# A change to a kernel

A Trainium2 kernel in Tile. Each change is traced through the code before it is run; then its result is given, and at the end why.

## The inputs

From the reference program:

~~~python
D_MODEL = 2048
BATCH = 1
SEQ = 256
DEPTH = 1
GLA_HEADS = 4
GLA_DK = D_MODEL // 2 // GLA_HEADS
GLA_DV = D_MODEL // GLA_HEADS
GLA_QK_W = GLA_HEADS * GLA_DK
GLA_V_W = GLA_HEADS * GLA_DV
GLA_LOWRANK = 16
GLA_GATE_NORM = 16.0
GLA_CHUNK = 64
DIL_PATTERNS = ((128, 1), (512, 4), (2048, 16))
DIL_SLOTS = 8
DIL_HEAD_DIM = 128
DIL_W = DIL_SLOTS * DIL_HEAD_DIM
DIL_STEPS = 128
DIL_BLOCK = 128
N_DIL_HEADS = len(DIL_PATTERNS) * DIL_SLOTS
REL_BUCKETS = 32
REL_MAX_DIST = 2048
D_FF = -(-8 * D_MODEL // (3 * 256)) * 256
RMS_EPS = 1e-6
NEG_INF = -1e30
D_IN = 2 * GLA_QK_W + 2 * GLA_V_W + GLA_LOWRANK + 3 * len(DIL_PATTERNS) * DIL_W + 2 * D_MODEL
kernel_name = "hybrid_gla_dilated_gated_merge"
_first_inputs = setup_inputs
_narrow_inputs = setup_inputs
~~~

The reference program's inputs, by name, type and shape:

~~~text
x: float32 [1, 256, 2048]
attn_norm: float32 [1, 2048]
w_in: float32 [1, 2048, 19472]
w_gk_up: float32 [1, 16, 1024]
b_gk: float32 [1, 1024]
gla_norm: float32 [1, 512]
b_gate: float32 [1, 4096]
w_branch_gla: float32 [1, 2048, 2048]
w_branch_dil: float32 [1, 1024, 2048]
w_out: float32 [1, 2048, 2048]
ffn_norm: float32 [1, 2048]
w_ffn_in: float32 [1, 2048, 11264]
w_ffn_out: float32 [1, 5632, 2048]
rel_bias: float32 [32, 24]
final_norm: float32 [2048]
~~~

## The kernel

This version passes the check below. Parts that the changes do not touch are left out, as marked.

~~~python
import math
from collections import deque
from contextlib import ExitStack
import concourse.bass as bass
import concourse.tile as tile
from concourse import mybir
from concourse.masks import make_identity
from concourse._compat import with_exitstack
F32 = mybir.dt.float32
F32R = mybir.dt.float32r
AF = mybir.ActivationFunctionType
ALU = mybir.AluOpType
AX = mybir.AxisListType
P = 128
D = 2048
S = 256
FF = 5632
KT = D // P
EPS = 1e-6
DILS = (1, 4, 16)
NEG = -1e30
C_Q, C_K, C_V, C_G, C_LR, C_DIL = 0, 1024, 2048, 4096, 6144, 6160
C_GA = C_DIL + 9 * 1024
C_GB = C_GA + D
class HiLo:
    def __init__(self, tiles):
        self.t = [t.rearrange("p (a w q) -> p a w q", a=2, w=2) for t in tiles]
    def hi(self, j):
        return self.t[j // 2][:, j % 2, 0]
    def lo(self, j):
        return self.t[j // 2][:, j % 2, 1]
    def both(self, j):
        return self.t[j // 2][:, j % 2].rearrange("p w q -> p (w q)")
class Job:
    def __init__(self, kind, w, row0, nkt, col0, ncols, ktu, acts, evac, pre=None, pairs=None):
        self.pairs = pairs
        self.kind, self.w, self.row0, self.nkt = kind, w, row0, nkt
        self.col0, self.ncols, self.ktu = col0, ncols, ktu
        self.acts, self.evac, self.pre = acts, evac, pre or {}
@with_exitstack
def trunk_layer(ctx: ExitStack, tc: tile.TileContext, x, attn_norm, w_in, w_gk_up, b_gk, gla_norm,
                b_gate, w_branch_gla, w_branch_dil, w_out, ffn_norm, w_ffn_in, w_ffn_out, rel_bias,
                final_norm, onehot, out):
    nc = tc.nc
    x, w_in, w_gk_up, out = x[0], w_in[0], w_gk_up[0], out[0]
    w_branch_gla, w_branch_dil, w_out = w_branch_gla[0], w_branch_dil[0], w_out[0]
    w_ffn_in, w_ffn_out = w_ffn_in[0], w_ffn_out[0]
    const = ctx.enter_context(tc.tile_pool(name="const", bufs=1))
    ring = ctx.enter_context(tc.tile_pool(name="ring", bufs=1))
    blk = ctx.enter_context(tc.tile_pool(name="blk", bufs=1))
    psum = ctx.enter_context(tc.tile_pool(name="psum", bufs=1, space=bass.MemoryType.PSUM))
    dram = ctx.enter_context(tc.tile_pool(name="dram", bufs=1, space=bass.MemoryType.DRAM))
    ctx.enter_context(tc.manual_schedule())
    def ps_acc():
        return psum.tile([P, 512], F32, name="acc", tag="acc", bufs=4)
    def ps_a():
        return psum.tile([P, 1024], F32, name="psa", tag="psa", bufs=1)
    def ps_b():
        return psum.tile([P, 512], F32, name="psb", tag="psb", bufs=2)
    def ps_pair(i):
        if i < 2:
            return [ps_acc(), ps_acc()]
        if i == 3:
            return [ps_b(), ps_b()]
        t = ps_a()
        return [t[:, 0:512], t[:, 512:1024]]
    def block(tag, i, dt=F32):
        return blk.tile([P, 1024], dt, name=f"{tag}{i}", tag=f"{tag}{i}", bufs=1)
    def hl_block(tag, i):
        return HiLo([block(tag, j, F32R) for j in (i, i + 1)])
    def split_act(hl, src):
        for i in range(2):
            act(hl.t[i][:, :, 0], src[:, 2 * i:2 * i + 2], AF.Copy)
        for i in range(2):
            nc.vector.tensor_sub(hl.t[i][:, :, 1], src[:, 2 * i:2 * i + 2], hl.t[i][:, :, 0].bitcast(F32))
    NRAW, LA = 3, 4
    SETS = {AF.Ln: "natural_log_exp_and_others", AF.Exp: "natural_log_exp_and_others",
            AF.Silu: "silu_and_others", AF.Sigmoid: "sigmoid_and_others"}
    table = [None]
    def need(func):
        if SETS[func] != table[0]:
            table[0] = SETS[func]
            nc.scalar.preload_act_table_set(table[0])
    def act(o, i, func, **kw):
        if func in SETS:
            need(func)
        nc.scalar.activation(o, i, func, **kw)
    need(AF.Ln)
    grow = const.tile([16, P], F32, name="grow")
    nc.scalar.dma_start(grow, attn_norm[0].rearrange("(a p) -> a p", p=P))
    rows = const.tile([20, P], F32, name="rows")
    for r0, v, n in ((0, ffn_norm[0], 16), (16, gla_norm[0], 4)):
        nc.scalar.dma_start(rows[r0:r0 + n], v.rearrange("(a p) -> a p", p=P))
    xb = []
    units, subs, jobs = [], [], []
    def load_x(tag, i0):
        tiles = []
        for c in range(4):
            t = block(tag, i0 + c).rearrange("p (a f) -> p a f", a=2)
            nc.sync.dma_start(t, x[:, c * 512:(c + 1) * 512].rearrange("(a p) f -> p a f", p=P))
            tiles.append(t)
        return tiles
    ident = const.tile([P, P], F32, name="ident")
    make_identity(nc, ident)
    epst = const.tile([P, 1], F32, name="epst")
    nc.vector.memset(epst, EPS)
    def add(job):
        jobs.append(job)
        job.subs = []
        job.units = []
        u1 = 0
        while u1 < job.nkt:
            u0, k = u1, 2 if not jobs[1:] and u1 < 4 else min(job.ktu, job.nkt - u1)
            u1 += k
            unit = dict(job=job, k0=u0, k=k, raw=None)
            units.append(unit)
            ns = 2 if k * job.ncols > 1024 else 1
            step = -(-k // ns)
            for s0 in range(0, k, step):
                sub = dict(job=job, unit=unit, s0=s0, k0=u0 + s0, k=min(step, k - s0), idx=len(job.subs),
                           first=s0 == 0)
                job.subs.append(sub)
                subs.append(sub)
        for i, s in enumerate(job.subs):
            s["last"] = i == len(job.subs) - 1
    def dma(unit):
        job = unit["job"]
        k, n = unit["k"], job.ncols
        unit["raw"] = ring.tile([P, 2048], F32, name="raw", tag="raw", bufs=NRAW)
        r0 = job.row0 + unit["k0"] * P
        nc.sync.dma_start(unit["raw"][:, :k * n].rearrange("p (a n) -> p a n", a=k),
                          job.w[r0:r0 + k * P, job.col0:job.col0 + n].rearrange("(a p) n -> p a n", p=P))
    def split(sub):
        n, k = sub["job"].ncols, sub["k"]
        src = sub["unit"]["raw"][:, sub["s0"] * n:(sub["s0"] + k) * n]
        if sub["job"] is jobs[-1] and sub["idx"] > LA:
            wh, wl = (block("h", 2 * (sub["idx"] - LA) + i, F32R) for i in range(2))
        else:
            wh = ring.tile([P, 1024], F32R, name="wh", tag="wh", bufs=LA + 1)
            wl = ring.tile([P, 1024], F32R, name="wl", tag="wl", bufs=LA + 1)
        act(wh[:, :k * n], src, AF.Copy)
        nc.vector.tensor_sub(wl[:, :k * n], src, wh[:, :k * n].bitcast(F32))
        sub["w"] = [t[:, :k * n].rearrange("p (a n) -> p a n", a=k) for t in (wh, wl)]
    def mains(sub, only=None, part=None):
        job = sub["job"]
        n = job.ncols
        wh, wl = sub["w"]
        if not hasattr(job, "acc"):
            if job.pairs or job.kind == "G":
                job.banks = [b for i in job.pairs or [0] for b in ps_pair(i)]
                if job.kind == "F":
                    job.acc = [job.banks[j // 2][:, (j % 2) * 256:(j % 2) * 256 + 256] for j in range(n // P)]
                else:
                    job.acc = [b[:, :n] if job.kind == "T" else b for b in job.banks]
            elif n <= 256:
                t = ps_acc()
                job.acc = [t[:, 0:256], t[:, 256:512]]
                job.banks = [t]
            elif job.kind == "F":
                job.banks = [ps_acc(), ps_acc()]
                job.acc = [job.banks[j // 2][:, (j % 2) * 256:(j % 2) * 256 + 256] for j in range(n // P)]
            else:
                job.banks = [ps_acc(), ps_acc()]
                job.acc = [b[:, :n] for b in job.banks]
        per_bank = max(1, len(job.acc) // len(job.banks))
        for kk in range(sub["k"]):
            ki = sub["k0"] + kk
            hl, aj = job.acts(ki)
            hi, lo = hl.hi(aj), hl.lo(aj)
            first, last = ki == 0, ki == job.nkt - 1
            if job.kind == "G":
                for j in range(n // P):
                    nc.tensor.matmul(job.acc[j], wh[:, kk, j * P:(j + 1) * P], hl.both(aj), start=first,
                                     stop=last, skip_group_check=True)
                    nc.tensor.matmul(job.acc[j][:, 0:S], wl[:, kk, j * P:(j + 1) * P], hi, start=False,
                                     stop=last, skip_group_check=True)
                continue
            if job.kind == "F":
                groups = [[(wh[:, kk, j * P:(j + 1) * P], hi), (wh[:, kk, j * P:(j + 1) * P], lo),
                           (wl[:, kk, j * P:(j + 1) * P], hi)] for j in range(n // P)]
            else:
                groups = [[(hi[:, a * P:(a + 1) * P], wh[:, kk]), (hi[:, a * P:(a + 1) * P], wl[:, kk]),
                           (lo[:, a * P:(a + 1) * P], wh[:, kk])] for a in range(2)]
            for j, g in enumerate(groups):
                if only not in (None, j):
                    continue
                for i, (st, mv) in enumerate(g):
                    dst = job.acc[j]
                    if part is not None:
                        dst, mv = job.banks[1 + part][:, 0:S], mv[:, part * S:part * S + S]
                    nc.tensor.matmul(dst, st, mv, start=first and i == 0 and j % per_bank == 0,
                                     stop=last and i == 2, skip_group_check=True)
    queue = deque()
    def advance(n=1):
        for _ in range(n):
            if not queue:
                return
            try:
                next(queue[0][1])
                queue[0][2] ^= 1
            except StopIteration:
                queue.popleft()
                return
    def idle(n):
        for _ in range(2 * n + 1):
            yield
    def push(tag, gen):
        queue.append([tag, gen, 0])
    def drain(tag):
        while any(t == tag for t, _, _ in queue):
            advance()
    def col_rstd(name, ss, n):
        p, w = ss.shape
        v = const.tile([p, w], F32, name=f"v_{name}", tag=f"v_{name}")
        r = const.tile([p, w], F32, name=f"r_{name}", tag=f"r_{name}")
        t = const.tile([p, w], F32, name=f"t_{name}", tag=f"t_{name}")
        nc.vector.tensor_scalar(v, ss, 1.0 / n, EPS, op0=ALU.mult, op1=ALU.add)
        act(t, v, AF.Ln)
        act(r, t, AF.Exp, scale=-0.5)
        nc.vector.tensor_mul(t, r, r)
        nc.vector.scalar_tensor_tensor(t, t, -0.5, v, op0=ALU.mult, op1=ALU.mult)
        nc.vector.scalar_tensor_tensor(r, t, 1.5, r, op0=ALU.add, op1=ALU.mult)
        return r
    def row_bcast(name, r):
        pt = ps_b()
        for a in range(2):
            nc.tensor.transpose(pt[:, a * P:(a + 1) * P], r[:, a:a + 1].to_broadcast([P, P]), ident)
        R = const.tile([P, S], F32, name=name)
        nc.scalar.copy(R, pt[:, :S])
        return R
    def scale_split(hl, pt, gcol, js=range(4)):
        for j in js:
            act(hl.hi(j), pt[j], AF.Copy, scale=gcol[:, j:j + 1])
        for j in js:
            nc.vector.scalar_tensor_tensor(hl.lo(j), pt[j], gcol[:, j:j + 1], hl.hi(j).bitcast(F32),
                                           op0=ALU.mult, op1=ALU.subtract)
    def quarters(t):
        return [t[:, j * S:(j + 1) * S] for j in range(4)]
    def to_blocks(tiles, gcol, hl, js, pt):
        for j in js:
            for a in range(2):
                nc.tensor.transpose(pt[j][:, a * P:(a + 1) * P], tiles[:, a, j * P:(j + 1) * P], ident)
        yield
        scale_split(hl, pt, gcol, js)
    hT, x1T = [], []
    def acts_of(blocks):
        return lambda ki: (blocks[ki // 4], ki % 4)
    env = {}
    def fold(job, dst, R=None):
        n = len(job.acc)
        for j in range(n):
            t = const.tile([P, S], F32, name="fold", tag="fold", bufs=2)
            act(t, job.acc[j][:, S:2 * S], AF.Copy)
            nc.vector.tensor_add(dst[:, j], job.acc[j][:, 0:S], t)
        if R:
            nc.vector.tensor_mul(dst, dst, env[R][:, None, :].to_broadcast([P, n, S]))
    def scaled(job, dst, R):
        if job.kind == "G":
            fold(job, dst, R)
            return
        for i, b in enumerate(job.banks):
            nc.vector.tensor_mul(dst[:, 2 * i:2 * i + 2], b.rearrange("p (a t) -> p a t", a=2),
                                 env[R][:, None, :].to_broadcast([P, 2, S]))
    def view(key, slot, a, fresh=True):
        if key not in env:
            env[key] = block("z", slot).rearrange("p (a t) -> p a t", a=a)
        return env[key]
    gctx = ExitStack()
    gtmp = gctx.enter_context(tc.tile_pool(name="gtmp", bufs=1))
    wgk = gtmp.tile([17, 1024], F32, name="wgk")
    nc.gpsimd.dma_start(wgk[0:16], w_gk_up)
    nc.gpsimd.dma_start(wgk[16:17], b_gk)
    lrn = gtmp.tile([P, 2, 16], F32, name="lrn")
    lrT = gtmp.tile([17, S], F32, name="lrT")
    nc.vector.memset(lrT, 1.0)
    inside = gtmp.tile([P, 2 * S], F32, name="inside")
    nc.vector.memset(inside, 1.0)
    nc.vector.memset(inside[:, ::64], 0.0)
    def g_chunk(lo, hi, slots, base):
        def go(job):
            for a in range(2):
                c = lo
                while c < hi:
                    sc = env["rstd"][:, a:a + 1]
                    if c >= 1024:
                        act(lrn[:, a], job.acc[a][:, c - lo:hi - lo], AF.Copy, scale=sc)
                        c = hi
                        continue
                    j = c // 512
                    e = min(hi, (j + 1) * 512)
                    g = view(("g", base + j), slots[j], 2)
                    act(g[:, a, c - j * 512:e - j * 512], job.acc[a][:, c - lo:e - lo],
                                         AF.Silu, scale=sc)
                    c = e
        return go
    def evac_t(key, slot, then=None):
        def go(job):
            v = view(key, slot, 2)
            for a in range(2):
                act(v[:, a], job.acc[a], AF.Copy, scale=env["rstd"][:, a:a + 1])
            if then:
                then()
        return go
    def evac_zf(key, slot):
        def go(job):
            scaled(job, view(key, slot, 4), "R")
        return go
    oglaHL = {}
    def gla_lr():
        yield
        pt = ps_b()
        for a in range(2):
            nc.tensor.transpose(pt[0:16, a * P:(a + 1) * P], lrn[:, a], ident)
        yield
        nc.scalar.copy(lrT[0:16], pt[0:16, :S])
    def gla_head(h, half):
# ... lines 317 to 323 left out
        gk = gtmp.tile([P, 2, S], F32, name="gk", tag="gk")
        ge = gtmp.tile([P, 2, S], F32, name="ge", tag="ge")
        pb = gtmp.tile([P, 2, S], F32, name="pb", tag="pb")
        act(ge, pu, AF.Abs)
        act(ge, ge, AF.Exp, scale=-1.0)
# ... lines 329 to 336 left out
        qe = gtmp.tile([P, 2, S], F32, name="qe", tag="qe")
        ke = gtmp.tile([P, 2, S], F32, name="ke", tag="ke")
        kd = gtmp.tile([P, 2, S], F32, name="kd", tag="kd")
        bl = gtmp.tile([P, 2, 4], F32, name="bl", tag="bl")
        el = gtmp.tile([P, 2, 4], F32, name="el", tag="el")
        sA = gtmp.tile([P, 3, P], F32, name="sA", tag="sA")[:, 0:2]
        mA = gtmp.tile([P, 3, P], F32, name="mA", tag="mA")[:, 0:2]
        nc.vector.tensor_copy(bl, pb[:, :, 63::64])
        act(qe, pb, AF.Exp, scale=1.0 / 16.0)
        act(ke, pb, AF.Exp, scale=-1.0 / 16.0)
# ... lines 347 to 351 left out
        act(kd, kd, AF.Exp, scale=1.0 / 16.0)
# ... lines 353 to 362 left out
        vh = gtmp.tile([P, 2, 512], F32R, name="vh", tag="vh")
        vl = gtmp.tile([P, 2, 512], F32R, name="vl", tag="vl")
# ... lines 365 to 368 left out
        first = True
        for o, st, mv, m in ((0, ke[:, :, 0:128], qe[:, :, 0:128], 128),
                             (128, ke[:, :, 128:256], qe[:, :, 128:256], 128),
                             (256, sA, mA, 128),
                             (384, kd[:, :, 0:64], qe[:, :, 64:128], 64),
                             (448, kd[:, :, 128:192], qe[:, :, 192:256], 64)):
# ... lines 375 to 379 left out
        at = gtmp.tile([P, 3, P], F32, name="at", tag="at")
# ... lines 381 to 384 left out
        ah = gtmp.tile([P, 3, P], F32R, name="ah", tag="sA")
        al = gtmp.tile([P, 3, P], F32R, name="al", tag="mA")
# ... lines 387 to 397 left out
        ss = gtmp.tile([P, 2], F32, name="ss", tag="ss")
        junk = gtmp.tile([P, 512], F32, name="junk", tag="ge")
# ... lines 400 to 410 left out
        hl = hl_block("o", {2: 4, 3: 6, 0: 0, 1: 2}[h])
# ... lines 412 to 415 left out
    ftab = dram.tile([8, 3, 384], F32, name="ftab")
    def bias_table():
        rb = gtmp.tile([33, 24], F32, name="rb")
        oh = [gtmp.tile([33, 512], F32, name="oh", tag=t) for t in ("qe", "ke", "kd")]
        fs = [gtmp.tile([8, 384], F32, name="fs", tag=t) for t in ("gk", "ge", "at")]
# ... lines 421 to 432 left out
    def open_dil():
        drain("bias")
        drain("B")
        gctx.close()
        env["dp"] = dctx.enter_context(tc.tile_pool(name="dtmp", bufs=1))
        load_bias(0)
        for i in range(2):
            odil.append(HiLo([env["dp"].tile([P, 1024], F32R, name=f"od{i}{j}") for j in range(2)]))
    def load_bias(h):
        if h > 7:
            return
        t = env["T", h] = env["dp"].tile([P, 3, 256], F32, name="T", tag="T", bufs=2)
        f = ftab[:, :]
        nc.scalar.dma_start(t, bass.AP(tensor=f.tensor, offset=f.offset + h * 1152,
                                       ap=[[1, P], [384, 3], [1, 256]]))
    def softmax_rows(s, w, n):
        st = env["dp"].tile([P, 4], F32, name="st", tag="st", bufs=2)
        nc.vector.tensor_reduce(st[:, 0:1], s, AX.XY, ALU.max, negate=True)
        act(s, s, AF.Exp, bias=st[:, 0:1], accum_out=st[:, 1:2])
        nc.vector.reciprocal(st[:, 2:3], st[:, 1:2])
        nc.vector.tensor_scalar(s, s, st[:, 2:3], None, op0=ALU.mult)
    def dil_head(h, r):
        dp = env["dp"]
        T = env["T", h]
# ... lines 457 to 463 left out
        p1 = ps_a()
# ... lines 465 to 468 left out
        s1 = dp.tile([P, 3, 256], F32, name="s1", tag="s1")
# ... lines 470 to 478 left out
        s0 = dp.tile([P, 3, P], F32, name="s0", tag="s0")
# ... lines 480 to 488 left out
        e0 = dp.tile([P, 3, S], F32R, name="e0", tag="e0")
        l0 = dp.tile([P, 3, S], F32R, name="l0", tag="s1")
        e1 = dp.tile([P, 3, P], F32, name="e1", tag="e1")
# ... lines 492 to 501 left out
        vh = dp.tile([P, 3, P], F32R, name="vh", tag="s0")
        vl = dp.tile([P, 3, P], F32R, name="vl", tag="vl")
# ... lines 504 to 514 left out
        hl, j = odil[h // 4], h % 4
        act(hl.hi(j), po[:, :S], AF.Copy)
        nc.vector.tensor_sub(hl.lo(j), po[:, :S], hl.hi(j).bitcast(F32))
    def evac_qk(r, g, w, slot):
        def go(job):
            fold(job, view(("qk", r, g), slot, 4)[:, 2 * w:2 * w + 2], "R")
        return go
    h_acts = acts_of(hT)
    def win(kind, col, n, evac, pre=None):
        add(Job(kind, w_in, 0, KT, col, n, 8 if n <= 256 else 4, h_acts, evac, pre))
    def start_half(tag, heads):
        def go():
            for h in heads:
                push(tag, gla_head(h, tag))
        return go
    c0 = C_G + 1024
    for lo, hi in ((0, 348), (348, 694), (694, 1040)):
        ev = g_chunk(lo, hi, (0, 1), 2)
        if hi == 1040:
            def ev(job, f=ev):
                f(job)
                push("A", gla_lr())
# ... lines 537 to 543 left out
    win("F", C_K, 512, evac_zf(("k", "B"), 8))
    win("F", C_Q, 512, evac_zf(("q", "B"), 9), {0: lambda: drain("A")})
    win("T", C_V, 512, evac_t(("v", 0), 0))
    def after_b():
        start_half("B", (0, 1))()
        push("bias", bias_table())
    win("T", C_V + 512, 512, evac_t(("v", 1), 1, after_b))
    def push_heads(r):
        for h in (2 * r, 2 * r + 1):
            push(f"D{r}", dil_head(h, r))
    def first_heads():
        open_dil()
        push_heads(0)
    for r in range(4):
        for g in range(3):
            base = C_DIL + 3072 * g + 256 * r
            first = {0: lambda r=r: drain(f"D{r - 2}")} if g == 0 else None
            slot = ((2, 3, 4), (8, 0, 1))[r % 2][g]
            win("G", base, 256, evac_qk(r, g, 0, slot), first)
            then = evac_qk(r, g, 1, slot)
            if r % 2 and g == 2:
                def then(job, f=then, r=r):
                    f(job)
                    push_heads(r)
            win("G", base + 1024, 256, then)
        if r % 2 == 0:
            for g in range(3):
                then = (first_heads if r == 0 else lambda: push_heads(2)) if g == 2 else None
                first = {0: lambda r=r: drain("D1" if r else "B")} if g == 1 else None
                win("T", C_DIL + 3072 * g + 2048 + 256 * r, 512,
                    evac_t(("vd", r // 2, g), ((5, 6, 7), (9, 5, 6))[r // 2][g], then), first)
    merged = []
    def gate_bias(key, slot, i, half):
        nc.gpsimd.dma_start(view(key, slot, 2), bass.AP(tensor=b_gate.tensor,
                                                        offset=b_gate.offset + half * D + 512 * i,
                                                        ap=[[0, P], [0, 2], [1, 512]]))
    def evac_gate(key):
        def go(job):
            z = env[key]
            for a in range(2):
                nc.vector.scalar_tensor_tensor(z[:, a], job.acc[a], env["rstd"][:, a:a + 1], z[:, a],
                                               op0=ALU.mult, op1=ALU.add)
            act(z, z, AF.Sigmoid)
        return go
    def turn_block(src, hl):
        yield from idle(1)
        pt = ps_a()
        for j in range(4):
            for a in range(2):
                nc.tensor.transpose(pt[:, j * S + a * P:j * S + a * P + P], src[:, a, j * P:(j + 1) * P], ident)
        yield
        split_act(hl, pt.rearrange("p (j t) -> p j t", j=4))
    def evac_branch(key, i, last):
        def go(job):
            z = env[key]
            for a in range(2):
                nc.vector.tensor_mul(z[:, a], job.acc[a], z[:, a])
                if last:
                    nc.vector.tensor_add(z[:, a], z[:, a], env["ga", i][:, a])
            if last:
                hl = hl_block("z", (4, 6, 8, 0)[i])
                merged.append(hl)
                push("M", turn_block(z, hl))
                for k in (("ga", i), ("gb", i)):
                    del env[k]
        return go
    ogla_acts = lambda ki: (oglaHL[ki // 4], ki % 4)
    odil_acts = acts_of(odil)
    turn = [0]
    def fpair():
        turn[0] += 1
        return [(0, 1, 3)[turn[0] % 3]]
    def ga_pre(i):
        def go():
            if i == 0:
                drain("D2")
            for half, key in enumerate(("ga", "gb")):
                gate_bias((key, i), 2 + half, i, half)
        return go
    for i in range(4):
        add(Job("T", w_in, 0, KT, C_GA + 512 * i, 512, 4, h_acts, evac_gate(("ga", i)), {0: ga_pre(i)}))
        add(Job("T", w_in, 0, KT, C_GB + 512 * i, 512, 4, h_acts, evac_gate(("gb", i))))
        add(Job("T", w_branch_gla, 0, 16, 512 * i, 512, 4, ogla_acts, evac_branch(("ga", i), i, False)))
        add(Job("T", w_branch_dil, 0, 8, 512 * i, 512, 4, odil_acts, evac_branch(("gb", i), i, True),
                {0: lambda: drain("D3")}))
    x1 = []
    ss1 = const.tile([P, 2, 4], F32, name="ss1")
    ss2 = const.tile([P, 2, 5], F32, name="ss2")
    def reload_x():
        dctx.close()
        env["fp"] = ctx.enter_context(tc.tile_pool(name="ftmp", bufs=1))
        x1.extend(load_x("o", 4))
        for i in range(2):
            t = block("o", i)
            env["fg", i] = t
            nc.gpsimd.dma_start(t, bass.AP(tensor=final_norm.tensor, offset=final_norm.offset + i * 1024,
                                           ap=[[0, P], [1, 1024]]))
    def ffn_norm_chunk(c):
        yield from idle(1)
        hl = hl_block("h", 2 * c)
        x1T.append(hl)
        yield from to_blocks(x1[c], cols[:, 4 * c:4 * c + 4], hl, range(4),
                             quarters(ps_a()))
        if c == 3:
            tot = const.tile([P, 2], F32, name="tot1")
            nc.vector.tensor_reduce(tot, ss1, AX.X, ALU.add)
            env["rstd2"] = col_rstd("ffn", tot, D)
    def evac_out(c):
        def go(job):
            for a in range(2):
                nc.vector.tensor_add(x1[c][:, a], job.acc[a], x1[c][:, a])
                junk = env["fp"].tile([P, 512], F32, name="junk", tag="junk")
                act(junk, x1[c][:, a], AF.Square, accum_out=ss1[:, a, c:c + 1])
            push("X", ffn_norm_chunk(c))
        return go
    merged_acts = acts_of(merged)
    for c in range(4):
        add(Job("T", w_out, 0, KT, 512 * c, 512, 4, merged_acts, evac_out(c),
                {0: reload_x} if c == 0 else None))
    aT = {}
    def evac_fgate(p):
        def go(job):
            z = env["fp"].tile([P, 2, 512], F32, name="sg", tag="sg", bufs=2)
            env["sg"] = z
            for a in range(2):
                act(z[:, a], job.acc[a], AF.Silu, scale=env["rstd2"][:, a:a + 1])
        return go
    def evac_fup(p):
        def go(job):
            z = env["sg"]
            for a in range(2):
                nc.vector.scalar_tensor_tensor(z[:, a], job.acc[a], env["rstd2"][:, a:a + 1], z[:, a],
                                               op0=ALU.mult, op1=ALU.mult)
            aT[p] = hl_block("z", (2 * p + 2) % 10)
            push("A", turn_block(z, aT[p]))
        return go
    def evac_down(c, last):
        def go(job):
            for a in range(2):
                nc.vector.tensor_add(x1[c][:, a], job.acc[a], x1[c][:, a])
                if last:
                    junk = env["fp"].tile([P, 512], F32, name="junk", tag="junk")
                    act(junk, x1[c][:, a], AF.Square, accum_out=ss2[:, a, c:c + 1])
                    fg = env["fg", c // 2][:, (c % 2) * 512:(c % 2) * 512 + 512]
                    nc.gpsimd.tensor_mul(x1[c][:, a], x1[c][:, a], fg)
        return go
    x1_acts = acts_of(x1T)
    def pair(p):
        for col, ev in ((512 * p, evac_fgate(p)), (FF + 512 * p, evac_fup(p))):
            first = (p, col) == (0, 0)
            add(Job("T", w_ffn_in, 0, KT, col, 512, 4, x1_acts, ev,
                    {5: lambda: drain("X")} if first else None, pairs=fpair()))
    def down(p0, n, last):
        acts = lambda ki, p0=p0: (aT[p0 + ki // 4], ki % 4)
        for c in range(4):
            pre = {2 * (n - 1): lambda: drain("A")} if c == 0 else None
            add(Job("T", w_ffn_out, p0 * 512, 4 * n, 512 * c, 512, 4, acts, evac_down(c, last), pre, pairs=fpair()))
    for p in range(11):
        pair(p)
        if p == 4:
            down(0, 4, False)
        if p == 8:
            down(4, 4, False)
    down(8, 3, True)
    def rows_to_cols(r, n, name):
        pt = ps_b()
        nc.tensor.transpose(pt[:, 0:n], r, ident[0:n, 0:n])
        c = const.tile([P, n], F32, name=name)
        nc.vector.tensor_copy(c, pt[:, 0:n])
        return c
    state = dict(unit=0, split=0)
    def next_dma():
        if state["unit"] < len(units):
            dma(units[state["unit"]])
            state["unit"] += 1
    def next_split():
        i = state["split"]
        if i < len(subs):
            split(subs[i])
            state["split"] += 1
            if i + 1 == len(subs) or subs[i + 1]["unit"] is not subs[i]["unit"]:
                next_dma()
    def load_half(i):
        if i % 2 == 0:
            xb.append(block("o", i // 2).rearrange("p (a f) -> p a f", a=2))
        nc.sync.dma_start(xb[i // 2][:, :, (i % 2) * 256:(i % 2) * 256 + 256],
                          x[:, i * 256:(i + 1) * 256].rearrange("(a p) f -> p a f", p=P))
    for i in range(6):
        load_half(i)
        if i in (0, 1, 3):
            next_dma()
    gcols = rows_to_cols(grow, 16, "gcols")
    ss0 = const.tile([P, 2, 4], F32, name="ss0")
    def prologue(i):
        c = i // 2
        if i % 2 == 0:
            hT.append(hl_block("h", 2 * c))
        js = [2 * (i % 2), 2 * (i % 2) + 1]
        t = ps_a() if i % 3 == 2 else ps_b()
        pt = {j: t[:, (j % 2) * S:(j % 2) * S + S] for j in js}
        for _ in to_blocks(xb[c], gcols[:, 4 * c:4 * c + 4], hT[c], js, pt):
            pass
    def squares(c):
        junk = gtmp.tile([P, 2, 512], F32, name="junk", tag="vh")
        act(junk[:, 0], xb[c][:, 0], AF.Square, accum_out=ss0[:, 0, c:c + 1])
        nc.vector.scalar_tensor_tensor(junk[:, 1], xb[c][:, 1], 1.0, xb[c][:, 1], op0=ALU.mult, op1=ALU.mult,
                                       accum_out=ss0[:, 1, c:c + 1])
    def input_rstd():
        tot = const.tile([P, 2], F32, name="tot0")
        nc.vector.tensor_reduce(tot, ss0, AX.X, ALU.add)
        env["rstd"] = col_rstd("attn", tot, D)
        need(AF.Silu)
        yield from idle(1)
        env["R"] = row_bcast("R", env["rstd"])
    done = 0
    for i in range(8):
# ... lines 760 to 766 left out
        if i == 1 or i > 2:
            mains(subs[done])
            done += 1
    while state["split"] < done + LA:
        next_split()
    cols = rows_to_cols(rows, 20, "cols")
    pending = None
    for i in range(done, len(subs) - len(jobs[-1].subs)):
        sub = subs[i]
        next_split()
        if i == 9:
            push("S", input_rstd())
        if pending and (pending is not jobs[0] or i >= 12):
            pending.evac(pending)
            pending = None
        hook = sub["job"].pre.get(sub["idx"])
        if hook:
            hook()
        advance()
        mains(sub)
        advance()
        if sub["last"]:
            pending = sub["job"]
    tot = const.tile([P, 2], F32, name="tot2")
    def add_tokens(src, a, q):
        w = slice(q * S, q * S + S)
        nc.vector.tensor_add(x1[3][:, a, w], src, x1[3][:, a, w])
        junk = env["fp"].tile([P, 512], F32, name="junk", tag="junk")
        act(junk[:, 0:S], x1[3][:, a, w], AF.Square, accum_out=ss2[:, a, 3 + q:4 + q])
    def finish_tokens(a):
        nc.vector.tensor_reduce(tot[:, a:a + 1], ss2[:, a], AX.X, ALU.add)
        r = col_rstd(f"fin{a}", tot[:, a:a + 1], D)
        for c in range(3):
            if c == 1:
                nc.scalar.mul(x1[c][:, a], x1[c][:, a], r)
            else:
                nc.vector.tensor_scalar(x1[c][:, a], x1[c][:, a], r, None, op0=ALU.mult)
            nc.sync.dma_start(out[a * P:(a + 1) * P, c * 512:(c + 1) * 512], x1[c][:, a])
        nc.vector.scalar_tensor_tensor(x1[3][:, a], x1[3][:, a], r, env["fg", 1][:, 512:1024],
                                       op0=ALU.mult, op1=ALU.mult)
        nc.sync.dma_start(out[a * P:(a + 1) * P, 1536:2048], x1[3][:, a])
    job = jobs[-1]
    job.pairs = [job.pairs[0], 2]
    need(AF.Ln)
    for i, sub in enumerate(job.subs):
        next_split()
        if pending:
            pending.evac(pending)
            pending = None
        mains(sub, 0)
    for q in range(2):
        for i, sub in enumerate(job.subs):
            mains(sub, 1, q)
        if q == 0:
            for k in range(2):
# ... lines 822 to 825 left out
_INS = ["x", "attn_norm", "w_in", "w_gk_up", "b_gk", "gla_norm", "b_gate", "w_branch_gla", "w_branch_dil",
        "w_out", "ffn_norm", "w_ffn_in", "w_ffn_out", "rel_bias", "final_norm"]
def _onehot():
    import numpy as np
    hot = np.zeros((33, 3, 384), np.float32)
    for g, d in enumerate(DILS):
        for i in range(384):
            delta = i - 127
            b = 32
            if 0 <= delta <= 128 * d and delta % d == 0:
                dist = np.maximum(delta, 1).astype(np.float64)
                b = delta if delta < 16 else min(
                    31, 16 + int((np.log(dist / 16) / math.log(2048 / 16) * 16).astype(np.int64)))
            hot[b, g, i] = 1.0
    return hot
def kernel(**inputs):
    import numpy as _np
    import concourse.bacc as _bacc
    import concourse.tile as _tile
    from concourse import mybir as _mybir
    from concourse.bass_utils import run_bass_kernel_spmd as _run
    nc = _bacc.Bacc("TRN2", target_bir_lowering=False, num_devices=1)
    arrays, args = {}, []
    host = {name: _np.ascontiguousarray(inputs[name]) for name in _INS}
    host["onehot"] = _onehot()
    for name, a in host.items():
        arrays[f"in_{name}_dram"] = a
        args.append(nc.dram_tensor(f"in_{name}_dram", a.shape, _mybir.dt.from_np(a.dtype), kind="ExternalInput").ap())
    args.append(nc.dram_tensor("out_0_dram", (1, S, D), _mybir.dt.float32, kind="ExternalOutput").ap())
# ... lines 855 to 859 left out
~~~

## The check

Each version is built for the chip and then run in the instruction-level simulator with its race detector on. The run must end, and the outputs must be finite and agree with the reference within bounds. A version can fail by a data race, a semaphore race, a deadlock, NaN or inf, wrong values, a read of memory that it has not written, or a refusal by the build. The simulator fills memory that was never written with NaN and refuses most reads of bytes that still belong to an earlier tile. Tile gives a tile its slot at its first write; tiles of one tag take their slots in the order in which the code first writes them, while other ready work may be reordered; a deadlock over slots is found when the kernel is built. The race detector takes semaphore waits and drains, with what follows from them, as order. Queue order serves between TensorE's matmuls and transposes, except in the row-tile case below; on another engine it does not order a compute instruction's write after an earlier compute instruction's read, whatever the distance. It also counts as data races, when nothing orders them, two engines on one PSUM bank and 32-partition quadrant, reads included; two matmuls from different row tiles of one tiling mode into one bank and quadrant; and two Pool instructions in which different Q7 cores both read or both write the same 16 partitions, the cores being counted from each operand's start partition. A wait on an engine's compute instruction covers its earlier compute instructions. Most reads of SBUF or PSUM bytes last written under another tensor's name are refused, padding included.

## Change 1, to the kernel above

~~~diff
--- before.py
+++ after.py
@@ -32,8 +32,10 @@
     def both(self, j):
         return self.t[j // 2][:, j % 2].rearrange("p w q -> p (w q)")
 class Job:
-    def __init__(self, kind, w, row0, nkt, col0, ncols, ktu, acts, evac, pre=None, pairs=None):
+    def __init__(self, kind, w, row0, nkt, col0, ncols, ktu, acts, evac, pre=None, pairs=None,
+                 col1=None, fast=(), forms=None):
         self.pairs = pairs
+        self.col1, self.fast, self.forms = col1, fast, forms
         self.kind, self.w, self.row0, self.nkt = kind, w, row0, nkt
         self.col0, self.ncols, self.ktu = col0, ncols, ktu
         self.acts, self.evac, self.pre = acts, evac, pre or {}
@@ -104,10 +106,75 @@
     make_identity(nc, ident)
     epst = const.tile([P, 1], F32, name="epst")
     nc.vector.memset(epst, EPS)
+    def add_steps(job):
+        seen = {}
+        for st in range(job.nkt // 2):
+            unit = dict(job=job, k0=2 * st, k=2, raw=None)
+            units.append(unit)
+            if st in job.fast:
+                plan = (("b11", ((0, "a11", "p1"),)), ("b2", ((0, "a12", "p2"), (1, "s4", "p3"))),
+                        ("t13", ((0, "s1", "p5"), (1, "s3", "p7"))), ("t24", ((0, "s2", "p6"), (1, "a22", "p4"))))
+            else:
+                plan = tuple((f"b{a + 1}", ((0, f"a1{a + 1}", "p2"), (1, f"a1{a + 1}", "p3"),
+                                            (0, f"a2{a + 1}", "p4"), (1, f"a2{a + 1}", "p8"))) for a in range(2))
+            for src, prods in plan:
+                sub = dict(job=job, unit=unit, step=st, src=src, idx=len(job.subs), prods=[])
+                for f, a, b in prods:
+                    pr = dict(f=f, a=a, b=b, first=b not in seen, last=False)
+                    seen[b] = pr
+                    sub["prods"].append(pr)
+                job.subs.append(sub)
+                subs.append(sub)
+        for pr in seen.values():
+            pr["last"] = True
+        for i, s in enumerate(job.subs):
+            s["last"] = i == len(job.subs) - 1
+    def raw_step(unit):
+        return unit["raw"].rearrange("p (a c n) -> p a c n", a=2, c=2)
+    def sums(sub):
+        if sub.get("src") not in ("t13", "t24"):
+            return
+        b = raw_step(sub["unit"])
+        if sub["src"] == "t13":
+            t = sub["unit"]["t"] = env["fp"].tile([P, 4, 512], F32, name="t", tag="t")
+            nc.vector.tensor_sub(t[:, 0:2], b[:, :, 1], b[:, 0])
+        else:
+            t = sub["unit"]["t"]
+            nc.vector.tensor_sub(t[:, 2], b[:, 1, 1], t[:, 0])
+            nc.vector.tensor_sub(t[:, 3], b[:, 1, 0], t[:, 2])
+    def step_src(sub):
+        b = raw_step(sub["unit"])
+        src = sub["src"]
+        if src == "b11":
+            return b[:, 0, 0:1]
+        if src[0] == "b":
+            return b[:, int(src[1]) - 1]
+        return sub["unit"]["t"][:, 0:2] if src == "t13" else sub["unit"]["t"][:, 2:4]
+    def step_acts(job, st, a):
+        if a[0] == "s":
+            f = job.forms(st)
+            return [f[:, w, int(a[1]) - 1] for w in range(2)]
+        hl, j = job.acts(2 * st + int(a[2]) - 1)
+        q = slice(0, P) if a[1] == "1" else slice(P, 2 * P)
+        return hl.hi(j)[:, q], hl.lo(j)[:, q]
+    def step_mains(sub):
+        job = sub["job"]
+        if not hasattr(job, "bank"):
+            acc = [ps_acc() for _ in range(4)] + ps_pair(2) + ps_pair(3)
+            job.bank = dict(zip(("p1", "p2", "p3", "p5", "p7", "p6", "p4", "p8"), acc))
+        for pr in sub["prods"]:
+            wh, wl = (t[:, pr["f"]] for t in sub["w"])
+            hi, lo = step_acts(job, sub["step"], pr["a"])
+            for i, (st, mv) in enumerate(((hi, wh), (hi, wl), (lo, wh))):
+                nc.tensor.matmul(job.bank[pr["b"]], st, mv, start=pr["first"] and i == 0,
+                                 stop=pr["last"] and i == 2, skip_group_check=True)
     def add(job):
         jobs.append(job)
         job.subs = []
         job.units = []
+        if job.kind == "S":
+            add_steps(job)
+            return
         u1 = 0
         while u1 < job.nkt:
             u0, k = u1, 2 if not jobs[1:] and u1 < 4 else min(job.ktu, job.nkt - u1)
@@ -128,9 +195,25 @@
         k, n = unit["k"], job.ncols
         unit["raw"] = ring.tile([P, 2048], F32, name="raw", tag="raw", bufs=NRAW)
         r0 = job.row0 + unit["k0"] * P
+        if job.kind == "S":
+            for a in range(2):
+                w = job.w[r0 + a * P:r0 + a * P + P]
+                nc.sync.dma_start(raw_step(unit)[:, a],
+                                  bass.AP(tensor=w.tensor, offset=w.offset + job.col0,
+                                          ap=[list(w.ap[0]), [job.col1 - job.col0, 2], [1, n]]))
+            return
         nc.sync.dma_start(unit["raw"][:, :k * n].rearrange("p (a n) -> p a n", a=k),
                           job.w[r0:r0 + k * P, job.col0:job.col0 + n].rearrange("(a p) n -> p a n", p=P))
     def split(sub):
+        if sub["job"].kind == "S":
+            src = step_src(sub)
+            n = src.shape[1]
+            wh, wl = (ring.tile([P, 1024], F32R, name=m, tag=m, bufs=LA + 1) for m in ("wh", "wl"))
+            wh, wl = (t[:, :n * 512].rearrange("p (a n) -> p a n", a=n) for t in (wh, wl))
+            act(wh, src, AF.Copy)
+            nc.vector.tensor_sub(wl, src, wh.bitcast(F32))
+            sub["w"] = [wh, wl]
+            return
         n, k = sub["job"].ncols, sub["k"]
         src = sub["unit"]["raw"][:, sub["s0"] * n:(sub["s0"] + k) * n]
         if sub["job"] is jobs[-1] and sub["idx"] > LA:
@@ -143,6 +226,9 @@
         sub["w"] = [t[:, :k * n].rearrange("p (a n) -> p a n", a=k) for t in (wh, wl)]
     def mains(sub, only=None, part=None):
         job = sub["job"]
+        if job.kind == "S":
+            step_mains(sub)
+            return
         n = job.ncols
         wh, wl = sub["w"]
         if not hasattr(job, "acc"):
@@ -633,11 +719,31 @@
         dctx.close()
         env["fp"] = ctx.enter_context(tc.tile_pool(name="ftmp", bufs=1))
         x1.extend(load_x("o", 4))
+    def load_fg():
         for i in range(2):
-            t = block("o", i)
+            t = block("h", 6 + i)
             env["fg", i] = t
             nc.gpsimd.dma_start(t, bass.AP(tensor=final_norm.tensor, offset=final_norm.offset + i * 1024,
                                            ap=[[0, P], [1, 1024]]))
+    FAST = (0, 1, 2, 4, 5, 6)
+    x1F = {}
+    def x1_forms():
+        yield from idle(1)
+        for n, st in enumerate(FAST):
+            t = x1T[st // 2].t[st % 2]
+            a = env["fp"].tile([P, 2, S], F32, name="fa", tag="u0")
+            f = env["fp"].tile([P, 4, P], F32, name="ff", tag="u1")
+            nc.vector.tensor_add(a, t[:, :, 0].bitcast(F32), t[:, :, 1].bitcast(F32))
+            nc.vector.tensor_add(f[:, 0], a[:, 0, P:], a[:, 1, P:])
+            nc.vector.tensor_sub(f[:, 2], a[:, 0, 0:P], a[:, 0, P:])
+            nc.vector.tensor_sub(f[:, 1], f[:, 0], a[:, 0, 0:P])
+            nc.vector.tensor_sub(f[:, 3], a[:, 1, 0:P], f[:, 1])
+            b = x1F[st] = block(*(("o", n) if n < 4 else ("z", 4 + n)), F32R).rearrange(
+                "p (w f q) -> p w f q", w=2, f=4)
+            act(b[:, 0], f, AF.Copy)
+            nc.vector.tensor_sub(b[:, 1], f, b[:, 0].bitcast(F32))
+            yield
+            yield
     def ffn_norm_chunk(c):
         yield from idle(1)
         hl = hl_block("h", 2 * c)
@@ -648,11 +754,12 @@
             tot = const.tile([P, 2], F32, name="tot1")
             nc.vector.tensor_reduce(tot, ss1, AX.X, ALU.add)
             env["rstd2"] = col_rstd("ffn", tot, D)
+            push("F", x1_forms())
     def evac_out(c):
         def go(job):
             for a in range(2):
                 nc.vector.tensor_add(x1[c][:, a], job.acc[a], x1[c][:, a])
-                junk = env["fp"].tile([P, 512], F32, name="junk", tag="junk")
+                junk = env["fp"].tile([P, 512], F32, name="junk", tag="u3")
                 act(junk, x1[c][:, a], AF.Square, accum_out=ss1[:, a, c:c + 1])
             push("X", ffn_norm_chunk(c))
         return go
@@ -668,42 +775,84 @@
             for a in range(2):
                 act(z[:, a], job.acc[a], AF.Silu, scale=env["rstd2"][:, a:a + 1])
         return go
-    def evac_fup(p):
+    held = []
+    def turn_up(p, z, hold):
+        aT[p] = hl_block("z", 2 * p % 8)
+        held.append(turn_block(z, aT[p]))
+        if not hold:
+            while held:
+                push("A" if len(held) > 1 else "A2", held.pop(0))
+    def evac_fup(p, hold):
         def go(job):
             z = env["sg"]
             for a in range(2):
                 nc.vector.scalar_tensor_tensor(z[:, a], job.acc[a], env["rstd2"][:, a:a + 1], z[:, a],
                                                op0=ALU.mult, op1=ALU.mult)
-            aT[p] = hl_block("z", (2 * p + 2) % 10)
-            push("A", turn_block(z, aT[p]))
+            turn_up(p, z, hold)
+        return go
+    def evac_step1(job):
+        u = job.u = [env["fp"].tile([P, 512], F32, name=f"u{i}", tag=f"u{i}") for i in range(4)]
+        b = job.bank
+        act(u[0], b["p1"], AF.Copy)
+        nc.vector.tensor_add(u[1], u[0], b["p6"])
+        nc.vector.tensor_add(u[2], u[1], b["p7"])
+        nc.vector.tensor_add(u[1], u[1], b["p5"])
+        nc.vector.tensor_add(u[3], u[2], b["p5"])
+    def evac_step2(p):
+        def go(job):
+            u, b = job.u, job.bank
+            z = env["fp"].tile([P, 2, 512], F32, name="sg", tag="sg", bufs=2)
+            nc.vector.tensor_add(z[:, 0], u[0], b["p2"])
+            act(z[:, 0], z[:, 0], AF.Silu, scale=env["rstd2"][:, 0:1])
+            nc.vector.tensor_add(u[1], u[1], b["p3"])
+            nc.vector.tensor_add(z[:, 1], u[2], b["p4"])
+            act(z[:, 1], z[:, 1], AF.Silu, scale=env["rstd2"][:, 1:2])
+            nc.vector.tensor_add(u[3], u[3], b["p8"])
+            for a in range(2):
+                nc.vector.scalar_tensor_tensor(z[:, a], u[1 + 2 * a], env["rstd2"][:, a:a + 1], z[:, a],
+                                               op0=ALU.mult, op1=ALU.mult)
+            turn_up(p, z, False)
         return go
     def evac_down(c, last):
         def go(job):
             for a in range(2):
                 nc.vector.tensor_add(x1[c][:, a], job.acc[a], x1[c][:, a])
                 if last:
-                    junk = env["fp"].tile([P, 512], F32, name="junk", tag="junk")
+                    junk = env["fp"].tile([P, 512], F32, name="junk", tag="u3")
                     act(junk, x1[c][:, a], AF.Square, accum_out=ss2[:, a, c:c + 1])
                     fg = env["fg", c // 2][:, (c % 2) * 512:(c % 2) * 512 + 512]
                     nc.gpsimd.tensor_mul(x1[c][:, a], x1[c][:, a], fg)
         return go
     x1_acts = acts_of(x1T)
-    def pair(p):
-        for col, ev in ((512 * p, evac_fgate(p)), (FF + 512 * p, evac_fup(p))):
+    def pair(p, hold):
+        for col, ev in ((512 * p, evac_fgate(p)), (FF + 512 * p, evac_fup(p, hold))):
             first = (p, col) == (0, 0)
             add(Job("T", w_ffn_in, 0, KT, col, 512, 4, x1_acts, ev,
-                    {5: lambda: drain("X")} if first else None, pairs=fpair()))
+                    {5: lambda: drain("X")} if first else None, pairs=[3] if col >= FF else [0]))
+    def fast_pair(p):
+        def start():
+            drain("F")
+            drain("A")
+            drain("A2")
+        job = Job("S", w_ffn_in, 0, KT, 512 * p, 512, 2, x1_acts, evac_step2(p), {0: start}, None,
+                  FF + 512 * p, FAST, lambda st: x1F[st])
+        add(job)
+        job.pre[len(job.subs) - 2] = lambda: evac_step1(job)
     def down(p0, n, last):
         acts = lambda ki, p0=p0: (aT[p0 + ki // 4], ki % 4)
         for c in range(4):
-            pre = {2 * (n - 1): lambda: drain("A")} if c == 0 else None
+            pre = {2 * (n - 2): lambda: drain("A"), 2 * (n - 1): lambda: drain("A2")} if c == 0 else None
+            if c == 0 and last:
+                pre[0] = load_fg
             add(Job("T", w_ffn_out, p0 * 512, 4 * n, 512 * c, 512, 4, acts, evac_down(c, last), pre, pairs=fpair()))
+    fastp = (1, 3, 4, 6, 8, 10)
     for p in range(11):
-        pair(p)
-        if p == 4:
-            down(0, 4, False)
-        if p == 8:
-            down(4, 4, False)
+        if p in fastp:
+            fast_pair(p)
+        else:
+            pair(p, p + 1 in fastp and p != 7)
+        if p in (3, 7):
+            down(p - 3, 4, False)
     down(8, 3, True)
     def rows_to_cols(r, n, name):
         pt = ps_b()
@@ -719,6 +868,8 @@
     def next_split():
         i = state["split"]
         if i < len(subs):
+            if i + 1 < len(subs):
+                sums(subs[i + 1])
             split(subs[i])
             state["split"] += 1
             if i + 1 == len(subs) or subs[i + 1]["unit"] is not subs[i]["unit"]:
@@ -791,7 +942,7 @@
     def add_tokens(src, a, q):
         w = slice(q * S, q * S + S)
         nc.vector.tensor_add(x1[3][:, a, w], src, x1[3][:, a, w])
-        junk = env["fp"].tile([P, 512], F32, name="junk", tag="junk")
+        junk = env["fp"].tile([P, 512], F32, name="junk", tag="u3")
         act(junk[:, 0:S], x1[3][:, a, w], AF.Square, accum_out=ss2[:, a, 3 + q:4 + q])
     def finish_tokens(a):
         nc.vector.tensor_reduce(tot[:, a:a + 1], ss2[:, a], AX.X, ALU.add)
~~~

### Trace

1. Inventory, in diff order.
- `Job` gains `col1`, `fast`, `forms`.
- `add_steps`, `sums`, `step_src`, `step_acts` and `step_mains` are new. They form a seven-product job "S", with tag `t` in `ftmp` and all 8 PSUM banks.
- `dma` and `split` get an S branch (tags `raw`, `wh`, `wl`).
- `load_fg` moves `final_norm` from o0/o1 to h6/h7.
- `x1_forms` writes tags u0, u1, o0-o3, z8, z9.
- Junk tiles take tag u3.
- `turn_up` adds a `held` list, and `aT` goes to z `2*p % 8`.
- `evac_step1` and `evac_step2` use u0-u3 and `sg`.
- `pair`, `fast_pair` and `down` get new hooks and `fpair` counts.
- `next_split` calls `sums(subs[i+1])` first.

2. Are the products algebraically right? Weights: `b[:, :, 1]-b[:, 0]` gives (b12-b11, b22-b12) = t1, t3. `t[:,2]` = b22-t1 = t2, and `t[:,3]` = b21-t2 = -t4. Activations: `f[:,0]` = a21+a22 = s1, `f[:,2]` = a11-a21 = s3, `f[:,1]` = s1-a11 = s2, `f[:,3]` = a12-s2 = s4. The index `int(a[1])-1` picks s1..s4 correctly.

3. Recombination: u1=p1+p6, u2=u1+p7, then u1+=p5 and u3=u2+p5. c11=p1+p2, c12=u1+p3, c21=u2+p4 (p4 carries -t4, hence the plus), c22=u3+p8. The gate is `z[:,0]`=c11, `z[:,1]`=c21; up is `u[1+2*a]` = c12, c22. Slow steps 3 and 7 add a11·b11 into p2, a11·b12 into p3, a21·b11 into p4 and a21·b12 into p8, then the b2 row likewise. These match, so the values are right.

4. Start and stop flags. p8 first occurs in step 3, where `b not in seen` holds; the others start in step 0. Each name has its own 2 KiB bank: acc×4 for p1,p2,p3,p5, the psa halves for p7,p6, and psb×2 for p4,p8. The Trainium skill (PSUM) says a `first_mm` clears the whole bank on the quadrants it writes, so no group clears another's bits.

5. `evac_step1` timing. Subs number 6·4+2·2 = 28 and the hook is at 26, the first sub of slow step 7. p1, p5, p6 and p7 end in step 6 (subs 22-25), all issued before. Subs 26 and 27 write only p2,p3,p4,p8, so the readers and the PE sit in different banks. Each DVE add takes one PSUM input and one from SBUF, which is legal.

6. Can a transpose needing psa be queued inside an S job, which holds psa until 26? That would deadlock, since the PE queue would block before the remaining products. The pending evac runs before hook 0. For p=0,2,5,9 `hold` is True, so nothing is pushed there. `start` drains F, A and A2; fast4 and fast8 follow down jobs, whose evacs push nothing. The queue is empty during every S job, which closes this.

7. Do held turns arrive in time? After fast1, fast3, fast6 and fast10 the pushes are A(p-1), A2(p). In down(0,4) sub 4 reads aT[2] and sub 6 reads aT[3]; the hooks are 4:A and 6:A2. In down(8,3) sub 2 reads aT[9] and sub 4 aT[10]; the hooks are 2:A, 4:A2 and 0:load_fg, with no key clash. In down(4,4), A2(6) was pushed before pair 7's 16 subs (32 advances, 5 per turn), and A2(7) is drained at 6. aT[8]'s turn is over before fast10's start.

8. The `sg` slots (2): z2 needs z0's turn. A(0) and A2(1) are pushed at pair 2 gate sub 0, and 16 advances pass before the gate evac at up sub 0; two turns take 10. z5 needs z3, turned in down(0). z7 needs z5 and z9 needs z7, by the same counts. z10 needs z8, turned before. No slot cycle.

9. The `t` tag (1 slot): `sums` for t13 runs in the `next_split` of b2, and t24's in that of t13. The next step's t13 comes two `next_split` calls after t24's split, so the earlier readers are already issued. t13 and t24 are never first in a unit, so their raw tile has been loaded, and `next_dma` comes after the last split of the unit. wh/wl: split of i+4 needs the slot of i-1, whose mains is issued.

10. DMA source: `w.ap[0]` is the row dimension with 128 rows; the second dim steps FF=5632 twice, then 512 elements. For p=10, col1 ends at 5632+5120+512 = 11264, in bounds. The destination `raw_step[:, a]` is [128,2,512], so both halves fill raw completely. For b11 `n`=1 and only `t[:,0]` is read.

11. Block reuse. o0-o3 were last read by `w_branch_gla`, before F. x1 sits in o4-o7. z8/z9 held merged[2], read through `w_out`; aT now stays in z0-z7, so the forms survive to fast10. aT[4] on z0/z1 follows down(0), which read aT[0]; aT[8] follows down(4). `x1_forms` is pushed after x1T[3] is written, by `drain("X")` at sub 5. Each form tile is written in full.

12. `load_fg` on h6/h7: the last reader is fast10, whose mains are all issued by down(8) sub 0. The last job's spare split, idx 5, takes h2/h3, not h6/h7. Its readers (`evac_down` last, the tail) come later.

13. PSUM pairs after the change: `fpair` is called 12 times, so the last job gets index 0, two acc tiles as before, plus pair 2. Call 5 gives psb right after pair 7's up on psb. The evac is issued before the mains, so that is a stall rather than a cycle.

14. Space: ftmp = t 8 KiB + u0-u3 8 KiB + sg 8 KiB = 24 KiB. The closed dtmp held at least od 16 + T 6 + s1 3 + e0 3 + s0, e1, vl 4.5 = 32.5 KiB, so the peak does not grow. u-tag sharing: fa, ff, junk and u are all 2 KiB, with readers issued before each reuse. evac_step1 follows `drain("F")`.

15. Omitted lines: the tail lines that use `job.banks` are partly unseen, but the diff changes nothing in them and the bank kinds are the same. Precision: the sums are fp32 and then split hi/lo as before, so only mild cancellation error is added.

16. No fault was found. The riskiest access is psa held across a whole S job against `turn_block`; the `drain` calls in `start`, with `hold`, close it. The forecast is a pass, the remaining doubt lying in builder details and numeric bounds.

Verdict before the run: it passes the check (chance of passing: 86 in 100).

### Result

The version passed the check. It also gave the right result on a Trainium2 chip.

## Why change 1 passed

A near version read memory that it had not written, or went out of bounds:

~~~text
RuntimeError: Attempt to read data for sbuf tensor z6_12561 (id: 1909) accessed memory that's potentially conflicting with
  - z6_10648 (line 70, id: 1589)
~~~

From that version to this one:

~~~diff
--- before.py
+++ after.py
@@ -851,5 +851,5 @@
             fast_pair(p)
         else:
-            pair(p, p + 1 in fastp)
+            pair(p, p + 1 in fastp and p != 7)
         if p in (3, 7):
             down(p - 3, 4, False)
~~~

The weak place is the held transpose. `turn_up` names the block at once, `aT[p] = hl_block("z", 2 * p % 8)`, but its first write is in `turn_block`, which is pushed only when `hold` is false. For p = 0, 2, 5, 9 a fast pair follows directly and its `evac_step2` releases the held generator. For p = 7, 8 is also in `fastp`, but `if p in (3, 7)` puts `down(4, 4, False)` in between. The near version held `turn_block` for 7. Hook 6 then ran `drain("A2")` with nothing of 7 queued, and sub 6 took `aT[7]`, whose blocks are z6 and z7 (14 % 8 = 6).

The message fits: the read is of one z6 tile, over bytes still under an earlier z6 tile, likely `aT[3]` (6 % 8 = 6). The clause `and p != 7` makes `hold` false. The evacuation at sub 0 of the down job then pushes the turn as "A2". Its five `advance` calls, two per sub, are over in sub 2, before `mains` reads it at sub 6; hook `2 * (n - 1)` = 6 is only a backstop. The rule comes from the message and the check: most reads need bytes written under that tile's name.

The trace in hindsight. Step 7 decided it: the turn of 7 is issued before sub 6 of `down(4,4)` reads `aT[7]`; step 6 lists the held pairs correctly as 0, 2, 5 and 9. One clause is inexact. Step 7 says "A2(7) is drained at 6", but the turn of 7 is pushed at sub 0 of `down(4,4)` and takes 5 advances, so it ends in sub 2 and the drain at sub 6 finds nothing left; the conclusion stands. Step 8's "z9 needs z7, by the same counts" holds with more room than 16 advances, since all of `down(4,4)` and fast pair 8 come before z9 is written. Step 15 rested on partly unseen tail lines and on a guess of "mild cancellation error"; the result settles that doubt within the check's bounds.

To carry over. When a change defers the work that fills a tile until a later job releases it, list for each iteration which job comes next in the built order, and check that the release precedes the first reader, including jobs inserted only at certain indices.
